# A change to a kernel

A Trainium2 kernel in raw Bass. Each change is traced through the code before it is run; then its result is given, and at the end why.

## The inputs

From the reference program:

~~~python
D_MODEL = 1024
BATCH = 1
SEQ = 512
DEPTH = 1
DEC_BATCH = 8
DEC_SEQ = 4
PAST_LEN = 512
PAGE_SIZE = 128
ATTN_W = D_MODEL // 2
POOL_W = D_MODEL - ATTN_W
HEAD_DIM = 64
QK_HEAD = 2 * HEAD_DIM
VAL_DIM = 2 * HEAD_DIM
N_HEADS = ATTN_W // VAL_DIM
QK_W = N_HEADS * QK_HEAD
POOL_WINDOWS = (2, 4, 8, 16)
N_POOL_GROUPS = len(POOL_WINDOWS)
POOL_GROUP_W = POOL_W // N_POOL_GROUPS
POOL_BUF = max(POOL_WINDOWS) - 1
IN_W = POOL_W + 2 * QK_W + N_HEADS * VAL_DIM
MIX_W = POOL_W + N_HEADS * VAL_DIM
N_EXPERTS = 32
TOP_K = 4
D_FF = D_MODEL
SWIGLU_LIMIT = 7.0
SWIGLU_ALPHA = 1.702
EXPERT_BLOCK = 128
Q_BLOCK = 128
RMS_EPS = 1e-6
NEG_INF = -1e30
kernel_name = 'hymba_pool_diffattn_moe_step'
_drawn_inputs = setup_inputs
def setup_inputs(seed: int = 0) -> dict:
    key = jax.random.key(seed)
    ks = jax.random.split(key, 26)
    f32 = jnp.float32
    n_pages = PAST_LEN // PAGE_SIZE
    n_used = DEC_BATCH * n_pages
    n_phys = n_used + max(1, n_used // 4)
    def nrm(k, shape, s):
        return jax.random.normal(k, shape, f32) * s
    page_table = jax.random.permutation(ks[5], n_phys)[:n_used].reshape(DEC_BATCH, n_pages).astype(jnp.int32)
    return {
        'x_prompt': nrm(ks[0], (BATCH, SEQ, D_MODEL), 1.0),
        'x_sample': nrm(ks[1], (DEC_BATCH, DEC_SEQ, D_MODEL), 1.0),
        'state_pool': nrm(ks[2], (DEPTH, DEC_BATCH, POOL_BUF, POOL_W), 1.0),
        'cache_k': nrm(ks[3], (DEPTH, n_phys, PAGE_SIZE, N_HEADS, QK_HEAD), 1.0),
        'cache_v': nrm(ks[4], (DEPTH, n_phys, PAGE_SIZE, N_HEADS, VAL_DIM), 1.0),
        'page_table': page_table,
        'norm1_g': 1.0 + nrm(ks[6], (DEPTH, D_MODEL), 0.02),
        'w_in': nrm(ks[7], (DEPTH, D_MODEL, IN_W), D_MODEL ** -0.5),
        'pool_w': nrm(ks[8], (DEPTH, N_POOL_GROUPS, POOL_GROUP_W, POOL_GROUP_W), POOL_GROUP_W ** -0.5),
        'pool_scale': 1.0 + nrm(ks[9], (DEPTH, POOL_W), 0.1),
        'lambda_q1': nrm(ks[10], (DEPTH, HEAD_DIM), 0.1),
        'lambda_k1': nrm(ks[11], (DEPTH, HEAD_DIM), 0.1),
        'lambda_q2': nrm(ks[12], (DEPTH, HEAD_DIM), 0.1),
        'lambda_k2': nrm(ks[13], (DEPTH, HEAD_DIM), 0.1),
        'subln_g': 1.0 + nrm(ks[14], (DEPTH, VAL_DIM), 0.02),
        'w_out': nrm(ks[15], (DEPTH, MIX_W, D_MODEL), MIX_W ** -0.5),
        'norm2_g': 1.0 + nrm(ks[16], (DEPTH, D_MODEL), 0.02),
        'router_w': nrm(ks[17], (DEPTH, D_MODEL, N_EXPERTS), D_MODEL ** -0.5),
        'router_b': nrm(ks[18], (DEPTH, N_EXPERTS), 0.01),
        'w1': nrm(ks[19], (DEPTH, N_EXPERTS, D_MODEL, 2 * D_FF), D_MODEL ** -0.5),
        'b1': nrm(ks[20], (DEPTH, N_EXPERTS, 2 * D_FF), 0.01),
        'w2': nrm(ks[21], (DEPTH, N_EXPERTS, D_FF, D_MODEL), D_FF ** -0.5),
        'b2': nrm(ks[22], (DEPTH, N_EXPERTS, D_MODEL), 0.01),
        'normf_g': 1.0 + nrm(ks[23], (D_MODEL,), 0.02),
    }
def setup_inputs(seed=0):
    import zlib
    import numpy as np
    out = dict(_drawn_inputs(seed))
    spreads = {}
    factors = {'lambda_q1': 3.948, 'b1': 8.0, 'b2': 8.0, 'normf_g': 2.903}
    for name, (base, spread) in spreads.items():
        noise = np.random.default_rng([zlib.crc32(name.encode()), seed]).standard_normal(out[name].shape)
        drawn = base * np.exp(spread * noise) if base else spread * noise
        out[name] = jnp.asarray(drawn.astype(out[name].dtype))
    for name, factor in factors.items():
        out[name] = (out[name] * factor).astype(out[name].dtype)
    return out
~~~

## The kernel

This version passes the check below. Parts that the changes do not touch are left out, as marked.

~~~python
import math
from contextlib import ExitStack
import numpy as np
import concourse.bass as bass
from concourse import mybir
ALU = mybir.AluOpType
ACT = mybir.ActivationFunctionType
F32 = mybir.dt.float32
F32R = mybir.dt.float32r
I32 = mybir.dt.int32
U32 = mybir.dt.uint32
AX = mybir.AxisListType.X
P = 128
D = 1024
SEQ = 512
NB = 8
NS = 4
NTOK = SEQ + NB * NS
TILES = [(0, 128), (128, 128), (256, 128), (384, 128), (512, 32)]
NT = len(TILES)
H = 4
HD = 64
PAST = 512
PAGES = 4
POOLW = 512
BUF = 15
NE = 32
TOPK = 4
KT = D // P
EPS = 1e-6
LAMBDA_INIT = 0.2
LIMIT = 7.0
GATED_TOP = 7.0 / (1.0 + math.exp(-1.702 * 7.0))
WINDOWS = (2, 4, 8, 16)
SLOPES = [2.0 ** (-8.0 * (h + 1) / H) for h in range(H)]
MASKED = 1e34
RAW, RAW_OWN, RING = 6, 4, 4
CH = 2048
W1C, W2C = 8, 4
PER = W1C + W2C
PRO = 12
TABLE = NE + 3
SPARE = NE + 2
UNUSED = 65536.0
A_V, A_QT, A_KT, A_DIST = 0, 2560, 4736, 6912
A_KN, A_BAND, A_US = 8000, 10560, 12352
A_XN, A_SQ1 = 8000, 9024
A_P, A_A, A_AT, A_ON, A_SQ = 8000, 10048, 11072, 12096, 12608
A_S, A_PT = 10240, 11328
A_H, A_XG, A_OH = 0, 5120, 6144
A_ACT, A_L, A_RAW = 7168, 8192, 9216
A_G2, A_H2T, A_SQ2, A_RW = 8192, 6144, 9216, 5120
A_RT, A_TRI, A_CUM = 5376, 5888, 10240
A_LAM, A_GSUB = 12864, 13120
ARENA = 13312
FINAL = (4, 0, 1, 2, 3)
SLOT_H = (0, 1, 3, 4, 2)
C_ID, C_IOTA = 0, 128
C_TOK = C_IOTA + 640
C_NEGM, C_M0, C_M1, C_SLOPE = C_TOK + 5, C_TOK + 6, C_TOK + 7, C_TOK + 8
C_EYE = C_TOK + 9
C_EPS = C_EYE + NE
NCONST = C_EPS + 1
# ... lines 64 to 110 left out
UNITS = units()
LAST_UNIT = [max(i for i, u in enumerate(UNITS) if u[0] == c) + 1 for c in range(8)]
def build(nc, a):
# ... lines 114 to 117 left out
    h2_dram = nc.dram_tensor("h2_rows", [NTOK, D], F32).ap()
    y_dram = nc.dram_tensor("expert_rows", [NTOK * TOPK, D], F32).ap()
    with ExitStack() as ctx:
        def sb(name, shape, dt=F32):
            return ctx.enter_context(nc.sbuf_tensor(name, shape, dt))
        def sem(name):
            return ctx.enter_context(nc.semaphore(name))
# ... lines 125 to 129 left out
        ar = sb("arena", [P, ARENA])
# ... lines 131 to 134 left out
        st = sb("stats", [P, 64])
# ... lines 136 to 150 left out
        ps = ctx.enter_context(nc.psum_tensor("ps", [P, 8, 512], F32))
        def A(at, *shape):
            n = int(np.prod(shape))
            v = ar[:, at:at + n]
            if len(shape) == 2:
                v = v.rearrange("p (a b) -> p a b", a=shape[0])
            if len(shape) == 3:
                v = v.rearrange("p (a b c) -> p a b c", a=shape[0], b=shape[1])
            return v
        ident = cst[:, C_ID:C_ID + P]
# ... lines 161 to 163 left out
        before = A(A_CUM, NT + 1, NE)
        tri, ones = A(A_TRI, P), A(A_TRI + P, P)
        iota = cst[:, C_IOTA:C_IOTA + 640]
        v_nat, q_t, k_t = A(A_V, NT, 512), A(A_QT, H, NTOK), A(A_KT, H, NTOK)
# ... lines 168 to 176 left out
        page = raw[:, 0:3, :].rearrange("p s (a n) -> p (s a) n", a=4)
        kt_s, q_blk = raw[:, 3, 0:1024].rearrange("p (a n) -> p a n", a=2), raw[:, 3, 1024:2048].rearrange("p (a n) -> p a n", a=32)
        pr = A(A_P, 4, 512)
        aa, at_sb = A(A_A, 2, 512), A(A_AT, 2, 512)
        o_nat, o_sq = A(A_ON, 512), A(A_SQ, 512)
        s_smp, p_t = A(A_S, 2, 544), A(A_PT, 2, 5, 64)
        p_cols = A(A_PT, 2 * 5 * 64 + 32)
        h_res, xg = A(A_H, NT, D), A(A_XG, D)
        onehot = t_hi[:, 0:NT, 3 * P:4 * P]
        vals_c = t_hi[:, NT, 3 * P:3 * P + 2 * NT].rearrange("p (t b) -> p t b", b=2)
# ... lines 187 to 195 left out
        choices += [y[:, i:i + 2, :].rearrange("p s n -> p (s n)").bitcast(F32) for y, i in ((hi, 0), (hi, 2), (lo, 0))]
        def y_fin(t):
            return raw[:, t // 2, D * (t % 2):D * (t % 2) + D]
        def sample_cols(y, t):
            return y[:, 4:8, 512 + 16 * t:528 + 16 * t].rearrange("p h (b q) -> p h b q", q=NS)
        def every_32(src):
            return src.rearrange("p h (b x) -> p h b x", x=32)[:, :, :, 0:NS]
# ... lines 203 to 214 left out
        s_dve, s_act_c, s_pool_c = sem("dve_chain"), sem("act_chain"), sem("pool_chain")
# ... lines 216 to 218 left out
        s_d, s_de, s_po, s_ph, s_pl = sem("pool_diff"), sem("pool_diff_out"), sem("pool_lin"), sem("pool_hi"), sem("pool_lo")
        s_sc, s_sb, s_mx, s_e = sem("scores_done"), sem("scores_biased"), sem("max_done"), sem("exp_done")
        s_a, s_atr, s_ate, s_pv = sem("weights_done"), sem("weights_transposed"), sem("weights_t_out"), sem("pv_done")
        s_oc = sem("o_copied")
        s_os, s_or, s_on, s_ot, s_oh_, s_ol = (sem(n) for n in ("o_squares", "o_root", "o_normed", "o_transposed", "o_hi", "o_lo"))
        s_pg = [sem(f"pages_loaded{i}") for i in range(3)]
        s_qb, s_kp, s_kc, s_sss = sem("q_blocks"), sem("pages_used"), sem("page_t_out"), sem("sample_scores")
        s_smx, s_se, s_sa, s_ptr, s_pe = (sem(n) for n in ("sample_max", "sample_exp", "sample_weights", "sample_wt", "sample_wt_out"))
        s_xr, s_w, s_he = [sem(f"x_reloaded{i}") for i in range(3)], sem("w_out_unit"), sem("h_unit")
        s_n2, s_r2, s_h2, s_h2d, s_h2t, s_h2e, s_lg, s_lge = (sem(n) for n in ("n2_squares", "n2_root", "h2_done", "h2_stored", "h2_transposed", "h2t_out", "router_done", "logits_out"))
        s_gm, s_ge, s_sel, s_rk, s_tab = sem("gate_max"), sem("gate_exp"), sem("selected"), sem("ranks"), sem("tables_done")
# ... lines 230 to 247 left out
        def first(m):
            return PRO + W1C + PER * (m - 1)
        def second(m):
            return PRO + W1C + PER * m + W1C
        EXTRA = PRO + PER * NE
# ... lines 253 to 402 left out
        def _(pool):
# ... lines 404 to 431 left out
            def reload_x(t, signal):
                src, r = x_in[t]
                n = TILES[t][1]
                pool.dma_start(h_res[0:n, SLOT_H[t], :], src[r:r + n, :]).then_inc(signal, 16)
            reload_x(0, s_xr[0])
            reload_x(1, s_xr[0])
            pool.wait_ge(s_qb, 2)
            pool.wait_ge(s_sss, NB * H)
            reload_x(2, s_xr[1])
            reload_x(3, s_xr[1])
            pool.dma_start(g2, a["norm2_g"].to_broadcast([P, D])).then_inc(s_late2, 16)
            pool.dma_start(rbias, a["router_b"].to_broadcast([P, NE])).then_inc(s_late2, 16)
# ... lines 444 to 523 left out
        def _(act_e):
            def gate_exp(t):
                n = TILES[t][1]
                act_e.wait_ge(s_gm, t + 1)
                act_e.activation(gate[0:n, t, :], top[0:n, 0:4], ACT.Exp, bias=st[0:n, 44:45], accum_out=st[0:n, 45:46]).then_inc(s_ge, 1)
# ... lines 529 to 598 left out
            def o_root(i, n):
                act_e.wait_ge(s_os, i + 1)
                act_e.activation(st[0:n, 28:32], st[0:n, 28:32], ACT.Sqrt, scale=1.0 / P, bias=eps[0:n]).then_inc(s_or, 1)
            def o_hi(i):
                act_e.wait_ge(s_ot, i + 1)
                src = ps[:, 7, :].rearrange("p (h c) -> p h c", c=P)
                if i < 4:
                    act_e.activation(t_hi[:, 4:8, P * i:P * i + P], src, ACT.Copy).then_inc(s_oh_, 1)
                else:
                    act_e.activation(sample_cols(t_hi, i - 4), every_32(src), ACT.Copy).then_inc(s_oh_, 1)
            def weights_t(i):
                nk = P * (i // 4 + 1)
                act_e.wait_ge(s_atr, i + 1)
                if i >= 2:
                    act_e.wait_ge(s_pv, i - 1)
                act_e.activation(at_sb[:, i % 2, 0:nk], ps[:, 4 + i % 2, 0:nk], ACT.Copy).then_inc(s_ate, 1)
            for i in range(17):
                if i < 16:
                    nk = P * (i // 4 + 1)
                    act_e.wait_ge(s_mx, i + 1)
                    for c in range(2):
                        w = pr[:, 2 * (i % 2) + c, 0:nk]
                        e = act_e.activation(w, w, ACT.Exp, bias=st[:, 20 + 2 * (i % 2) + c:21 + 2 * (i % 2) + c],
                                             accum_out=st[:, 24 + 2 * (i % 2) + c:25 + 2 * (i % 2) + c])
                    e.then_inc(s_e, 1)
                if i >= 1:
                    weights_t(i - 1)
                    if i >= 6 and i % 4 == 2:
                        o_root(i // 4 - 1, P)
                    if i >= 8 and i % 4 == 0:
                        o_hi(i // 4 - 2)
            o_root(3, P)
            act_e.wait_ge(s_ust, 32)
            def sample_exp(t):
                act_e.wait_ge(s_smx, t + 1)
                act_e.activation(s_smp[:, t, :], s_smp[:, t, :], ACT.Exp, bias=st[:, 32 + t:33 + t], accum_out=st[:, 34 + t:35 + t]).then_inc(s_se, 1)
            for m in range(NB * H):
                act_e.wait_ge(s_kp, m + 1)
                if m >= 2:
                    act_e.wait_ge(s_sss, m - 1)
                act_e.activation(kt_s[:, m % 2, :], ps[:, m % 3, :], ACT.Copy).then_inc(s_kc, 1)
                if m == 5:
                    o_hi(3)
                if m == 20:
                    sample_exp(0)
            sample_exp(1)
            start = Chunks(PRO, 0)
            def norm2_sums(t):
                n = TILES[t][1]
                act_e.wait_ge(s_he, 4 * t + 4)
                act_e.activation(sq2[0:n, :], h_res[0:n, SLOT_H[t], :], ACT.Square, accum_out=st[0:n, 36 + t:37 + t]).then_inc(s_n2, 1)
                act_e.wait_ge(s_n2, t + 1)
                act_e.activation(st[0:n, 36 + t:37 + t], st[0:n, 36 + t:37 + t], ACT.Sqrt, scale=1.0 / D, bias=eps[0:n]).then_inc(s_r2, 1)
            def h2_out(t):
                n = TILES[t][1]
                act_e.wait_ge(s_h2t, t + 1)
                if t >= 2:
                    act_e.wait_ge(s_lg, t - 1)
                src = ps[:, 0:2, :].rearrange("p b (k c) -> p (b k) c", c=P)[:, :, 0:n]
                act_e.activation(h2_t[:, t % 2, :].rearrange("p (k c) -> p k c", c=P)[:, :, 0:n], src, ACT.Copy).then_inc(s_h2e, 1)
            o_root(4, P)
            norm2_sums(0)
            norm2_sums(1)
            o_hi(4)
            norm2_sums(2)
            h2_out(0)
            o_root(5, P)
            norm2_sums(3)
            o_hi(5)
            h2_out(1)
            gate_exp(0)
            h2_out(2)
            gate_exp(1)
            act_e.activation(st[:, 60:61], eps, ACT.Sqrt)
            norm2_sums(4)
            act_e.activation(st[:, 61:62], eps, ACT.Exp)
            h2_out(3)
            h2_out(4)
            gate_exp(2)
            gate_exp(3)
            gate_exp(4)
            def expert_hi(ck, j):
                act_e.wait_ge(s_pc, ck.number(j) - PRO - RING + 1)
                split_hi(ck.raw_slot(j), ck.slot(j), ck.loaded(j))
# ... lines 683 to 777 left out
        def _(v):
            chain = [0]
            def link(ins):
                chain[0] += 1
                ins.then_inc(s_dve, 1)
                v.wait_ge(s_dve, chain[0])
# ... lines 784 to 840 left out
            def o_squares(i):
                if i > 0:
                    v.wait_ge(s_ot, i)
                v.tensor_copy(o_nat, ps[:, 6, :]).then_inc(s_oc, 1)
                v.wait_ge(s_oc, i + 1)
                link(v.tensor_tensor(o_sq, o_nat, o_nat, ALU.mult))
                v.tensor_reduce(st[:, 28:32], o_sq.rearrange("p (h c) -> p h c", c=P), AX, ALU.add).then_inc(s_os, 1)
            def o_norm(i):
                ov = o_nat.rearrange("p (h c) -> p h c", c=P)
                v.wait_ge(s_or, i + 1)
                link(v.reciprocal(st[:, 28:32], st[:, 28:32]))
                link(v.tensor_tensor(ov, ov, st[:, 28:32].unsqueeze(2).to_broadcast([P, 4, P]), ALU.mult))
                v.tensor_tensor(ov, ov, gsub.unsqueeze(1).to_broadcast([P, 4, P]), ALU.mult).then_inc(s_on, 1)
            def o_lo(i):
                v.wait_ge(s_oh_, i + 1)
                src = ps[:, 7, :].rearrange("p (h c) -> p h c", c=P)
                if i < 4:
                    v.tensor_tensor(t_lo[:, 4:8, P * i:P * i + P], src, t_hi[:, 4:8, P * i:P * i + P].bitcast(F32), ALU.subtract).then_inc(s_ol, 1)
                else:
                    v.tensor_tensor(sample_cols(t_lo, i - 4), every_32(src), sample_cols(t_hi, i - 4).bitcast(F32), ALU.subtract).then_inc(s_ol, 1)
            def bias_max(i):
                qt, h = i // 4, i % 4
                nk = P * (qt + 1)
                v.wait_ge(s_sc, i + 1)
                p2 = 2 * (i % 2)
                for c in range(2):
                    e = v.scalar_tensor_tensor(out=pr[:, p2 + c, 0:nk], in0=dist[:, 384 - P * qt:384 - P * qt + nk], scalar=-SLOPES[h],
                                               in1=ps[:, p2 + c, 0:nk], op0=ALU.mult, op1=ALU.add)
                e.then_inc(s_sb, 1)
                v.wait_ge(s_sb, i + 1)
                v.tensor_reduce(st[:, 20 + p2:22 + p2], pr[:, p2:p2 + 2, 0:nk], AX, ALU.max, negate=True).then_inc(s_mx, 1)
            def weights(i):
# ... lines 873 to 883 left out
            def sample_queries():
                v.wait_ge(s_qb, 1)
                for h in range(H):
                    for c in range(2):
                        rows = slice(HD * c, HD * c + HD)
                        dst = q_blk.rearrange("p (b h) n -> p b h n", h=H)[rows, :, h, 8 * h + 4 * c:8 * h + 4 * c + 4]
                        last = v.tensor_copy(dst, q_t[rows, h, 512:544].rearrange("p (b q) -> p b q", q=NS))
                last.then_inc(s_qb, 1)
            v.wait_ge(s_outp, 16 * 5)
            v.wait_ge(s_ust, 32)
            bias_max(0)
            for i in range(16):
                if i + 1 < 16:
                    bias_max(i + 1)
                weights(i)
                if i == 2:
                    sample_queries()
                if i % 4 == 1 and i >= 5:
                    v.wait_ge(s_pv, i - 1)
                    o_squares(i // 4 - 1)
                if i % 4 == 2 and i >= 6:
                    o_norm(i // 4 - 1)
                if i % 4 == 0 and i >= 8:
                    o_lo(i // 4 - 2)
            o_lo(2)
            v.wait_ge(s_pv, 16)
            o_squares(3)
            o_norm(3)
            o_lo(3)
            def sample_softmax(t):
                v.wait_ge(s_sss, 16 * (t + 1))
                v.scalar_tensor_tensor(out=s_smp[:, t, 0:512], in0=dist_s[:, 0:512], scalar=cst[:, C_SLOPE:C_SLOPE + 1],
                                       in1=ps[:, 4 + t, :], op0=ALU.mult, op1=ALU.add)
                link(v.scalar_tensor_tensor(out=s_smp[:, t, 512:544], in0=dist_s[:, 512 + 32 * t:544 + 32 * t], scalar=cst[:, C_SLOPE:C_SLOPE + 1],
                                            in1=ps[:, 3 + 3 * t, 0:32], op0=ALU.mult, op1=ALU.add))
                v.tensor_reduce(st[:, 32 + t:33 + t], s_smp[:, t, :], AX, ALU.max, negate=True).then_inc(s_smx, 1)
                v.wait_ge(s_se, t + 1)
                link(v.reciprocal(st[:, 34 + t:35 + t], st[:, 34 + t:35 + t]))
                link(v.tensor_tensor(st[:, 34 + t:35 + t], st[:, 34 + t:35 + t], st[:, 18:19], ALU.mult))
                v.tensor_scalar(s_smp[:, t, :], s_smp[:, t, :], st[:, 34 + t:35 + t], None, ALU.mult).then_inc(s_sa, 1)
            def sample_weights(t):
                v.wait_ge(s_ptr, t + 1)
                v.wait_ge(s_pcz, 1)
                w = ps[:, 0 + t, :].rearrange("p (k x c q) -> p k x c q", k=4, c=2, q=NS)
                for k in range(4):
                    e = v.tensor_copy(p_t[:, t, k, :].rearrange("p (x q) -> p x q", q=NS), w[:, k, :, 0, :])
                wn = ps[0:32, 2 + 3 * t, 0:P].rearrange("p (x c q) -> p x c q", c=2, q=NS)
                pn = p_t[0:32, t, 4, :].rearrange("p (x q) -> p x q", q=NS)
                link(v.tensor_copy(pn, wn[:, :, 0, :]))
                for k in range(4):
                    v.tensor_tensor(p_t[:, t, k, :].rearrange("p (x q) -> p x q", q=NS), p_t[:, t, k, :].rearrange("p (x q) -> p x q", q=NS), w[:, k, :, 1, :], ALU.add)
                v.tensor_tensor(pn, pn, wn[:, :, 1, :], ALU.add).then_inc(s_pe, 1)
            def residual(t, chunks=range(4)):
                n = TILES[t][1]
                v.wait_ge(s_xr[t // 2], 16 if t == 4 else 32)
                for c in chunks:
                    i = 4 * t + c
                    v.wait_ge(s_w, i + 1)
                    dst = h_res[0:n, SLOT_H[t], 256 * c:256 * c + 256]
                    v.tensor_tensor(dst, ps[0:n, 3 + i % 2, 0:256], dst, ALU.add).then_inc(s_he, 1)
            def norm2(t):
                n = TILES[t][1]
                v.wait_ge(s_r2, t + 1)
                link(v.reciprocal(st[0:n, 36 + t:37 + t], st[0:n, 36 + t:37 + t]))
                if t >= 2:
                    v.wait_ge(s_h2t, t - 1)
                    v.wait_ge(s_h2d, 16 * (t - 1))
                v.scalar_tensor_tensor(out=h2[0:n, t % 2, :], in0=h_res[0:n, SLOT_H[t], :], scalar=st[0:n, 36 + t:37 + t], in1=g2[0:n, :],
                                       op0=ALU.mult, op1=ALU.mult).then_inc(s_h2, 1)
# ... lines 953 to 974 left out
                v.tensor_scalar(gate[0:n, t, :], gate[0:n, t, :], st[0:n, 46:47], None, ALU.mult).then_inc(s_sel, 1)
            sample_softmax(0)
            sample_softmax(1)
            sample_weights(0)
            residual(0)
            v.wait_ge(s_kp, NB * H + 4 * H)
            o_squares(4)
            o_norm(4)
            sample_weights(1)
            residual(1)
            start = Chunks(PRO, 0)
            v.wait_ge(s_late2, 64)
            v.memset(before[:, 0, :], 0.0)
            link(v.memset(sel, 0.0))
            norm2(0)
            o_lo(4)
            residual(2)
            norm2(1)
            v.wait_ge(s_kp, 2 * NB * H)
            o_squares(5)
            o_norm(5)
            residual(3)
            o_lo(5)
            norm2(2)
            choose(0)
            residual(4, (0, 1))
            norm2(3)
            choose(1)
            residual(4, (2, 3))
            norm2(4)
            choose(2)
            choose(3)
            choose(4)
            v.wait_ge(s_rk, 1)
# ... lines 1009 to 1129 left out
        def _(pe):
# ... lines 1131 to 1206 left out
            def scores(i):
                qt, h = i // 4, i % 4
                nk = P * (qt + 1)
                if i >= 2:
                    pe.wait_ge(s_sb, i - 1)
                for c in range(2):
                    rows = slice(HD * c, HD * c + HD)
                    last = pe.matmul(ps[:, 2 * (i % 2) + c, 0:nk], q_t[rows, h, P * qt:P * qt + P], k_t[rows, h, 0:nk], start=True, stop=True)
                last.then_inc(s_sc, 1)
            def o_transposes(i, n):
                pe.wait_ge(s_on, i + 1)
                if i:
                    pe.wait_ge(s_ol, i)
                for h in range(H):
                    last = pe.transpose(ps[:, 7, P * h:P * h + n], o_nat[0:n, P * h:P * h + P], ident[0:n, 0:n])
                last.then_inc(s_ot, 1)
            pe.wait_ge(s_pl, 4)
            scores(0)
            scores(1)
            for i in range(17):
                if i < 16:
                    if i + 2 < 16:
                        scores(i + 2)
                    pe.wait_ge(s_a, i + 1)
                    if i >= 2:
                        pe.wait_ge(s_ate, i - 1)
                    for k in range(i // 4 + 1):
                        last = pe.transpose(ps[:, 4 + i % 2, P * k:P * k + P], aa[:, i % 2, P * k:P * k + P], ident)
                    last.then_inc(s_atr, 1)
                if i >= 1:
                    qt, h = (i - 1) // 4, (i - 1) % 4
                    if h == 0 and qt:
                        pe.wait_ge(s_oc, qt)
                    if h == 2 and qt:
                        o_transposes(qt - 1, P)
                    pe.wait_ge(s_ate, i)
                    for k in range(qt + 1):
                        last = pe.matmul(ps[:, 6, P * h:P * h + P], at_sb[:, (i - 1) % 2, P * k:P * k + P], v_nat[:, k, P * h:P * h + P], start=k == 0, stop=k == qt)
                    last.then_inc(s_pv, 1)
            def page_transposes(m):
                b, h = m // H, m % H
                if h == 0:
                    pe.wait_ge(s_pg[b % 3], 64 * (b // 3 + 1))
                if m >= 3:
                    pe.wait_ge(s_kc, m - 2)
                for k in range(PAGES):
                    last = pe.transpose(ps[:, m % 3, P * k:P * k + P], page[:, PAGES * (b % 3) + k, P * h:P * h + P], ident)
                last.then_inc(s_kp, 1)
            pe.wait_ge(s_qb, 2)
            pe.wait_ge(s_sb, 16)
            pe.wait_ge(s_ate, 16)
            page_transposes(0)
            for m in range(NB * H):
                b, h = m // H, m % H
                if m == 5:
                    o_transposes(3, P)
                if m + 1 < NB * H:
                    page_transposes(m + 1)
                pe.wait_ge(s_kc, m + 1)
                rows = slice(32 * (b % 4), 32 * (b % 4) + 32)
                pe.matmul(ps[rows, 4 + b // 4, :], q_blk[:, m, :], kt_s[:, m % 2, :], start=h == 0, stop=h == H - 1,
                          tile_position=(0, 32 * (b % 4)))
                pe.matmul(ps[rows, 3 + 3 * (b // 4), 0:32], q_blk[:, m, :], k_t[:, h, 512:544], start=h == 0, stop=h == H - 1,
                          tile_position=(0, 32 * (b % 4))).then_inc(s_sss, 1)
            def sample_transposes(t):
                pe.wait_ge(s_sa, t + 1)
                pe.wait_ge(s_kc, NB * H)
                for k in range(PAGES):
                    pe.transpose(ps[:, t, P * k:P * k + P], s_smp[:, t, P * k:P * k + P], ident)
                pe.transpose(ps[0:32, 2 + 3 * t, 0:P], s_smp[:, t, 512:544], ident).then_inc(s_ptr, 1)
            def sample_values(b):
                t, s = b // 4, NB + b
                pe.wait_ge(s_pe, t + 1)
                pe.wait_ge(s_pg[s % 3], 64 * (s // 3 + 1))
                if b % 4 == 0:
                    pe.wait_ge(s_oc, 4 + t)
                for h in range(H):
                    x = 5 * 64 * t + NS * (H * (b % 4) + h)
                    rows = slice(32 * (b % 4), 32 * (b % 4) + 32)
                    out = ps[rows, 6, P * h:P * h + P]
                    for k in range(PAGES):
                        pe.matmul(out, p_cols[:, x + 64 * k:x + 64 * k + 32], page[:, PAGES * (s % 3) + k, P * h:P * h + P],
                                  start=k == 0, stop=False, tile_position=(0, 32 * (b % 4)))
                    pe.matmul(out, p_cols[0:32, x + 256:x + 288], v_nat[0:32, 4, P * h:P * h + P],
                              start=False, stop=True, tile_position=(0, 32 * (b % 4))).then_inc(s_kp, 1)
            def out_product(t, chunks=range(4)):
                pe.wait_ge(s_ol, t + 1 if t < 4 else 6)
                for c in chunks:
                    i = 4 * t + c
                    if t == 0:
                        pe.wait_ge(s_lo, 8 + c + 1)
                    if i >= 2:
                        pe.wait_ge(s_he, i - 1)
                    w = [wv[0][(8 + c) % RING], wv[1][(8 + c) % RING]]
                    for k in range(KT):
                        last = three(ps[:, 3 + i % 2, 0:256], [y[:, k, P * t:P * t + P] for y in (t_hi, t_lo)],
                                     [y[:, k, :] for y in w], k == 0, k == KT - 1)
                    last.then_inc(s_w, 1)
            def h2_transposes(t):
                n = TILES[t][1]
                pe.wait_ge(s_h2, t + 1)
                if t >= 1:
                    pe.wait_ge(s_h2e, t)
                for k in range(KT):
                    last = pe.transpose(ps[:, k // 4, P * (k % 4):P * (k % 4) + n], h2[0:n, t % 2, P * k:P * k + P], ident[0:n, 0:n])
                last.then_inc(s_h2t, 1)
            def router(t):
                n = TILES[t][1]
                pe.wait_ge(s_h2e, t + 1)
                if t >= 2:
                    pe.wait_ge(s_lge, t - 1)
                hv = h2_t[:, t % 2, :].rearrange("p (k c) -> p k c", c=P)
                for k in range(KT):
                    last = pe.matmul(ps[0:n, 2 + 3 * (t % 2), 0:NE], hv[:, k, 0:n], rw[:, k, :], start=k == 0, stop=k == KT - 1)
                last.then_inc(s_lg, 1)
            for t in range(2):
                sample_transposes(t)
                out_product(t, (0, 1))
                sample_values(4 * t)
                out_product(t, (2, 3))
                for b in range(4 * t + 1, 4 * t + 4):
                    sample_values(b)
            o_transposes(4, P)
            out_product(2)
            pe.wait_ge(s_late2, 64)
            h2_transposes(0)
            out_product(3)
            router(0)
            o_transposes(5, P)
            h2_transposes(1)
            out_product(4, (0, 1))
            router(1)
            h2_transposes(2)
            out_product(4, (2, 3))
            router(2)
            h2_transposes(3)
            h2_transposes(4)
            router(3)
            router(4)
            pe.wait_ge(s_cum, NT)
            pe.matmul(ps[:, 0, 0:(NT + 1) * NE], ones, before.rearrange("p t e -> p (t e)"), start=True, stop=False)
# ... lines 1348 to 1452 left out
_OUTS = [
# ... lines 1454 to 1458 left out
def program(nc, shapes):
    aps = {n: nc.dram_tensor(n, s, mybir.dt.from_np(t), kind="ExternalInput").ap() for n, (s, t) in shapes.items()}
    for n, s in _OUTS:
        aps[n] = nc.dram_tensor("out_" + n, s, F32, kind="ExternalOutput").ap()
    build(nc, aps)
# ... lines 1464 to 1473 left out
~~~

## The check

Each version is built for the chip and then run in the instruction-level simulator with its race detector on. The run must end, and the outputs must be finite and agree with the reference within bounds. A version can fail by a data race, a semaphore race, a deadlock, NaN or inf, wrong values, a read of memory that it has not written, or a refusal by the build. The simulator fills memory that was never written with NaN and refuses most reads of bytes that still belong to an earlier tile.

## Change 1, to the kernel above

~~~diff
--- before.py
+++ after.py
@@ -196,6 +196,9 @@
         choices += [y[:, i:i + 2, :].rearrange("p s n -> p (s n)").bitcast(F32) for y, i in ((hi, 0), (hi, 2), (lo, 0))]
         def y_fin(t):
             return raw[:, t // 2, D * (t % 2):D * (t % 2) + D]
+        B_AT, B_PV, B_KT = 2, 3, 4
+        def o_bank(i):
+            return 5 if i < 4 else 7
         def sample_cols(y, t):
             return y[:, 4:8, 512 + 16 * t:528 + 16 * t].rearrange("p h (b q) -> p h b q", q=NS)
         def every_32(src):
@@ -223,6 +226,7 @@
         s_os, s_or, s_on, s_ot, s_oh_, s_ol = (sem(n) for n in ("o_squares", "o_root", "o_normed", "o_transposed", "o_hi", "o_lo"))
         s_pg = [sem(f"pages_loaded{i}") for i in range(3)]
         s_qb, s_kp, s_kc, s_sss = sem("q_blocks"), sem("pages_used"), sem("page_t_out"), sem("sample_scores")
+        s_nk = sem("new_key_scores")
         s_smx, s_se, s_sa, s_ptr, s_pe = (sem(n) for n in ("sample_max", "sample_exp", "sample_weights", "sample_wt", "sample_wt_out"))
         s_xr, s_w, s_he = [sem(f"x_reloaded{i}") for i in range(3)], sem("w_out_unit"), sem("h_unit")
         s_n2, s_r2, s_h2, s_h2d, s_h2t, s_h2e, s_lg, s_lge = (sem(n) for n in ("n2_squares", "n2_root", "h2_done", "h2_stored", "h2_transposed", "h2t_out", "router_done", "logits_out"))
@@ -437,6 +441,7 @@
             reload_x(1, s_xr[0])
             pool.wait_ge(s_qb, 2)
             pool.wait_ge(s_sss, NB * H)
+            pool.wait_ge(s_nk, 1)
             reload_x(2, s_xr[1])
             reload_x(3, s_xr[1])
             pool.dma_start(g2, a["norm2_g"].to_broadcast([P, D])).then_inc(s_late2, 16)
@@ -601,47 +606,51 @@
                 act_e.activation(st[0:n, 28:32], st[0:n, 28:32], ACT.Sqrt, scale=1.0 / P, bias=eps[0:n]).then_inc(s_or, 1)
             def o_hi(i):
                 act_e.wait_ge(s_ot, i + 1)
-                src = ps[:, 7, :].rearrange("p (h c) -> p h c", c=P)
+                src = ps[:, o_bank(i), :].rearrange("p (h c) -> p h c", c=P)
                 if i < 4:
                     act_e.activation(t_hi[:, 4:8, P * i:P * i + P], src, ACT.Copy).then_inc(s_oh_, 1)
                 else:
                     act_e.activation(sample_cols(t_hi, i - 4), every_32(src), ACT.Copy).then_inc(s_oh_, 1)
+            def exponents(i):
+                nk = P * (i // 4 + 1)
+                act_e.wait_ge(s_mx, i + 1)
+                for c in range(2):
+                    w = pr[:, 2 * (i % 2) + c, 0:nk]
+                    e = act_e.activation(w, w, ACT.Exp, bias=st[:, 20 + 2 * (i % 2) + c:21 + 2 * (i % 2) + c],
+                                         accum_out=st[:, 24 + 2 * (i % 2) + c:25 + 2 * (i % 2) + c])
+                e.then_inc(s_e, 1)
             def weights_t(i):
                 nk = P * (i // 4 + 1)
                 act_e.wait_ge(s_atr, i + 1)
                 if i >= 2:
                     act_e.wait_ge(s_pv, i - 1)
-                act_e.activation(at_sb[:, i % 2, 0:nk], ps[:, 4 + i % 2, 0:nk], ACT.Copy).then_inc(s_ate, 1)
-            for i in range(17):
-                if i < 16:
-                    nk = P * (i // 4 + 1)
-                    act_e.wait_ge(s_mx, i + 1)
-                    for c in range(2):
-                        w = pr[:, 2 * (i % 2) + c, 0:nk]
-                        e = act_e.activation(w, w, ACT.Exp, bias=st[:, 20 + 2 * (i % 2) + c:21 + 2 * (i % 2) + c],
-                                             accum_out=st[:, 24 + 2 * (i % 2) + c:25 + 2 * (i % 2) + c])
-                    e.then_inc(s_e, 1)
-                if i >= 1:
-                    weights_t(i - 1)
-                    if i >= 6 and i % 4 == 2:
-                        o_root(i // 4 - 1, P)
-                    if i >= 8 and i % 4 == 0:
-                        o_hi(i // 4 - 2)
-            o_root(3, P)
+                act_e.activation(at_sb[:, i % 2, 0:nk], ps[:, B_AT, 0:nk], ACT.Copy).then_inc(s_ate, 1)
+            def page_t(m):
+                act_e.wait_ge(s_kp, m + 1)
+                if m >= 2:
+                    act_e.wait_ge(s_sss, m - 1)
+                act_e.activation(kt_s[:, m % 2, :], ps[:, B_KT, :], ACT.Copy).then_inc(s_kc, 1)
+            page_t(0)
+            page_t(1)
+            for i in range(16):
+                exponents(i)
+                if i < 15:
+                    page_t(2 * i + 2)
+                weights_t(i)
+                if i < 15:
+                    page_t(2 * i + 3)
+                if i >= 5 and i % 4 == 1:
+                    o_root(i // 4 - 1, P)
+                if i >= 7 and i % 4 == 3:
+                    o_hi(i // 4 - 1)
             act_e.wait_ge(s_ust, 32)
             def sample_exp(t):
                 act_e.wait_ge(s_smx, t + 1)
                 act_e.activation(s_smp[:, t, :], s_smp[:, t, :], ACT.Exp, bias=st[:, 32 + t:33 + t], accum_out=st[:, 34 + t:35 + t]).then_inc(s_se, 1)
-            for m in range(NB * H):
-                act_e.wait_ge(s_kp, m + 1)
-                if m >= 2:
-                    act_e.wait_ge(s_sss, m - 1)
-                act_e.activation(kt_s[:, m % 2, :], ps[:, m % 3, :], ACT.Copy).then_inc(s_kc, 1)
-                if m == 5:
-                    o_hi(3)
-                if m == 20:
-                    sample_exp(0)
+            sample_exp(0)
             sample_exp(1)
+            o_root(3, P)
+            o_hi(3)
             start = Chunks(PRO, 0)
             def norm2_sums(t):
                 n = TILES[t][1]
@@ -656,25 +665,25 @@
                     act_e.wait_ge(s_lg, t - 1)
                 src = ps[:, 0:2, :].rearrange("p b (k c) -> p (b k) c", c=P)[:, :, 0:n]
                 act_e.activation(h2_t[:, t % 2, :].rearrange("p (k c) -> p k c", c=P)[:, :, 0:n], src, ACT.Copy).then_inc(s_h2e, 1)
-            o_root(4, P)
             norm2_sums(0)
             norm2_sums(1)
-            o_hi(4)
+            o_root(4, P)
             norm2_sums(2)
             h2_out(0)
-            o_root(5, P)
-            norm2_sums(3)
-            o_hi(5)
             h2_out(1)
             gate_exp(0)
+            gate_exp(1)
+            o_root(5, P)
+            o_hi(4)
             h2_out(2)
-            gate_exp(1)
+            o_hi(5)
+            norm2_sums(3)
+            gate_exp(2)
+            h2_out(3)
             act_e.activation(st[:, 60:61], eps, ACT.Sqrt)
             norm2_sums(4)
             act_e.activation(st[:, 61:62], eps, ACT.Exp)
-            h2_out(3)
             h2_out(4)
-            gate_exp(2)
             gate_exp(3)
             gate_exp(4)
             def expert_hi(ck, j):
@@ -841,7 +850,7 @@
             def o_squares(i):
                 if i > 0:
                     v.wait_ge(s_ot, i)
-                v.tensor_copy(o_nat, ps[:, 6, :]).then_inc(s_oc, 1)
+                v.tensor_copy(o_nat, ps[:, B_PV if i < 4 else 6, :]).then_inc(s_oc, 1)
                 v.wait_ge(s_oc, i + 1)
                 link(v.tensor_tensor(o_sq, o_nat, o_nat, ALU.mult))
                 v.tensor_reduce(st[:, 28:32], o_sq.rearrange("p (h c) -> p h c", c=P), AX, ALU.add).then_inc(s_os, 1)
@@ -853,7 +862,7 @@
                 v.tensor_tensor(ov, ov, gsub.unsqueeze(1).to_broadcast([P, 4, P]), ALU.mult).then_inc(s_on, 1)
             def o_lo(i):
                 v.wait_ge(s_oh_, i + 1)
-                src = ps[:, 7, :].rearrange("p (h c) -> p h c", c=P)
+                src = ps[:, o_bank(i), :].rearrange("p (h c) -> p h c", c=P)
                 if i < 4:
                     v.tensor_tensor(t_lo[:, 4:8, P * i:P * i + P], src, t_hi[:, 4:8, P * i:P * i + P].bitcast(F32), ALU.subtract).then_inc(s_ol, 1)
                 else:
@@ -865,7 +874,7 @@
                 p2 = 2 * (i % 2)
                 for c in range(2):
                     e = v.scalar_tensor_tensor(out=pr[:, p2 + c, 0:nk], in0=dist[:, 384 - P * qt:384 - P * qt + nk], scalar=-SLOPES[h],
-                                               in1=ps[:, p2 + c, 0:nk], op0=ALU.mult, op1=ALU.add)
+                                               in1=ps[:, c, 0:nk], op0=ALU.mult, op1=ALU.add)
                 e.then_inc(s_sb, 1)
                 v.wait_ge(s_sb, i + 1)
                 v.tensor_reduce(st[:, 20 + p2:22 + p2], pr[:, p2:p2 + 2, 0:nk], AX, ALU.max, negate=True).then_inc(s_mx, 1)
@@ -892,30 +901,27 @@
             v.wait_ge(s_outp, 16 * 5)
             v.wait_ge(s_ust, 32)
             bias_max(0)
+            sample_queries()
             for i in range(16):
                 if i + 1 < 16:
                     bias_max(i + 1)
                 weights(i)
-                if i == 2:
-                    sample_queries()
+                if i % 4 == 0 and i >= 4:
+                    v.wait_ge(s_pv, i)
+                    o_squares(i // 4 - 1)
                 if i % 4 == 1 and i >= 5:
-                    v.wait_ge(s_pv, i - 1)
-                    o_squares(i // 4 - 1)
-                if i % 4 == 2 and i >= 6:
                     o_norm(i // 4 - 1)
-                if i % 4 == 0 and i >= 8:
-                    o_lo(i // 4 - 2)
-            o_lo(2)
+                if i % 4 == 3 and i >= 7:
+                    o_lo(i // 4 - 1)
             v.wait_ge(s_pv, 16)
             o_squares(3)
-            o_norm(3)
-            o_lo(3)
             def sample_softmax(t):
                 v.wait_ge(s_sss, 16 * (t + 1))
+                v.wait_ge(s_nk, 1)
                 v.scalar_tensor_tensor(out=s_smp[:, t, 0:512], in0=dist_s[:, 0:512], scalar=cst[:, C_SLOPE:C_SLOPE + 1],
-                                       in1=ps[:, 4 + t, :], op0=ALU.mult, op1=ALU.add)
+                                       in1=ps[:, 6 + t, :], op0=ALU.mult, op1=ALU.add)
                 link(v.scalar_tensor_tensor(out=s_smp[:, t, 512:544], in0=dist_s[:, 512 + 32 * t:544 + 32 * t], scalar=cst[:, C_SLOPE:C_SLOPE + 1],
-                                            in1=ps[:, 3 + 3 * t, 0:32], op0=ALU.mult, op1=ALU.add))
+                                            in1=ps[:, B_AT, 32 * t:32 * t + 32], op0=ALU.mult, op1=ALU.add))
                 v.tensor_reduce(st[:, 32 + t:33 + t], s_smp[:, t, :], AX, ALU.max, negate=True).then_inc(s_smx, 1)
                 v.wait_ge(s_se, t + 1)
                 link(v.reciprocal(st[:, 34 + t:35 + t], st[:, 34 + t:35 + t]))
@@ -975,34 +981,35 @@
                 v.tensor_scalar(gate[0:n, t, :], gate[0:n, t, :], st[0:n, 46:47], None, ALU.mult).then_inc(s_sel, 1)
             sample_softmax(0)
             sample_softmax(1)
+            o_norm(3)
+            residual(0)
+            o_lo(3)
             sample_weights(0)
-            residual(0)
-            v.wait_ge(s_kp, NB * H + 4 * H)
-            o_squares(4)
-            o_norm(4)
-            sample_weights(1)
-            residual(1)
             start = Chunks(PRO, 0)
             v.wait_ge(s_late2, 64)
             v.memset(before[:, 0, :], 0.0)
             link(v.memset(sel, 0.0))
             norm2(0)
-            o_lo(4)
+            residual(1)
+            sample_weights(1)
+            norm2(1)
+            v.wait_ge(s_kp, NB * H + 4 * H)
+            o_squares(4)
             residual(2)
-            norm2(1)
+            o_norm(4)
+            norm2(2)
+            choose(0)
+            choose(1)
             v.wait_ge(s_kp, 2 * NB * H)
             o_squares(5)
             o_norm(5)
+            o_lo(4)
             residual(3)
             o_lo(5)
-            norm2(2)
-            choose(0)
-            residual(4, (0, 1))
             norm2(3)
-            choose(1)
-            residual(4, (2, 3))
+            choose(2)
+            residual(4)
             norm2(4)
-            choose(2)
             choose(3)
             choose(4)
             v.wait_ge(s_rk, 1)
@@ -1207,70 +1214,84 @@
             def scores(i):
                 qt, h = i // 4, i % 4
                 nk = P * (qt + 1)
-                if i >= 2:
-                    pe.wait_ge(s_sb, i - 1)
+                if i >= 1:
+                    pe.wait_ge(s_sb, i)
                 for c in range(2):
                     rows = slice(HD * c, HD * c + HD)
-                    last = pe.matmul(ps[:, 2 * (i % 2) + c, 0:nk], q_t[rows, h, P * qt:P * qt + P], k_t[rows, h, 0:nk], start=True, stop=True)
+                    last = pe.matmul(ps[:, c, 0:nk], q_t[rows, h, P * qt:P * qt + P], k_t[rows, h, 0:nk], start=True, stop=True)
                 last.then_inc(s_sc, 1)
+            def weight_transposes(i):
+                pe.wait_ge(s_a, i + 1)
+                if i >= 1:
+                    pe.wait_ge(s_ate, i)
+                for k in range(i // 4 + 1):
+                    last = pe.transpose(ps[:, B_AT, P * k:P * k + P], aa[:, i % 2, P * k:P * k + P], ident)
+                last.then_inc(s_atr, 1)
             def o_transposes(i, n):
                 pe.wait_ge(s_on, i + 1)
                 if i:
                     pe.wait_ge(s_ol, i)
                 for h in range(H):
-                    last = pe.transpose(ps[:, 7, P * h:P * h + n], o_nat[0:n, P * h:P * h + P], ident[0:n, 0:n])
+                    last = pe.transpose(ps[:, o_bank(i), P * h:P * h + n], o_nat[0:n, P * h:P * h + P], ident[0:n, 0:n])
                 last.then_inc(s_ot, 1)
-            pe.wait_ge(s_pl, 4)
-            scores(0)
-            scores(1)
-            for i in range(17):
-                if i < 16:
-                    if i + 2 < 16:
-                        scores(i + 2)
-                    pe.wait_ge(s_a, i + 1)
-                    if i >= 2:
-                        pe.wait_ge(s_ate, i - 1)
-                    for k in range(i // 4 + 1):
-                        last = pe.transpose(ps[:, 4 + i % 2, P * k:P * k + P], aa[:, i % 2, P * k:P * k + P], ident)
-                    last.then_inc(s_atr, 1)
-                if i >= 1:
-                    qt, h = (i - 1) // 4, (i - 1) % 4
-                    if h == 0 and qt:
-                        pe.wait_ge(s_oc, qt)
-                    if h == 2 and qt:
-                        o_transposes(qt - 1, P)
-                    pe.wait_ge(s_ate, i)
-                    for k in range(qt + 1):
-                        last = pe.matmul(ps[:, 6, P * h:P * h + P], at_sb[:, (i - 1) % 2, P * k:P * k + P], v_nat[:, k, P * h:P * h + P], start=k == 0, stop=k == qt)
-                    last.then_inc(s_pv, 1)
+            def values(i):
+                qt, h = i // 4, i % 4
+                if h == 0 and qt:
+                    pe.wait_ge(s_oc, qt)
+                if h == 1 and qt:
+                    o_transposes(qt - 1, P)
+                pe.wait_ge(s_ate, i + 1)
+                for k in range(qt + 1):
+                    last = pe.matmul(ps[:, B_PV, P * h:P * h + P], at_sb[:, i % 2, P * k:P * k + P], v_nat[:, k, P * h:P * h + P], start=k == 0, stop=k == qt)
+                last.then_inc(s_pv, 1)
             def page_transposes(m):
                 b, h = m // H, m % H
                 if h == 0:
                     pe.wait_ge(s_pg[b % 3], 64 * (b // 3 + 1))
-                if m >= 3:
-                    pe.wait_ge(s_kc, m - 2)
+                if m >= 1:
+                    pe.wait_ge(s_kc, m)
                 for k in range(PAGES):
-                    last = pe.transpose(ps[:, m % 3, P * k:P * k + P], page[:, PAGES * (b % 3) + k, P * h:P * h + P], ident)
+                    last = pe.transpose(ps[:, B_KT, P * k:P * k + P], page[:, PAGES * (b % 3) + k, P * h:P * h + P], ident)
                 last.then_inc(s_kp, 1)
-            pe.wait_ge(s_qb, 2)
-            pe.wait_ge(s_sb, 16)
-            pe.wait_ge(s_ate, 16)
-            page_transposes(0)
-            for m in range(NB * H):
+            def sample_scores(m):
                 b, h = m // H, m % H
-                if m == 5:
-                    o_transposes(3, P)
                 if m + 1 < NB * H:
                     page_transposes(m + 1)
+                if m == 0:
+                    pe.wait_ge(s_qb, 2)
                 pe.wait_ge(s_kc, m + 1)
                 rows = slice(32 * (b % 4), 32 * (b % 4) + 32)
-                pe.matmul(ps[rows, 4 + b // 4, :], q_blk[:, m, :], kt_s[:, m % 2, :], start=h == 0, stop=h == H - 1,
-                          tile_position=(0, 32 * (b % 4)))
-                pe.matmul(ps[rows, 3 + 3 * (b // 4), 0:32], q_blk[:, m, :], k_t[:, h, 512:544], start=h == 0, stop=h == H - 1,
+                pe.matmul(ps[rows, 6 + b // 4, :], q_blk[:, m, :], kt_s[:, m % 2, :], start=h == 0, stop=h == H - 1,
                           tile_position=(0, 32 * (b % 4))).then_inc(s_sss, 1)
+            def new_key_scores():
+                pe.wait_ge(s_ate, 16)
+                for m in range(NB * H):
+                    b, h = m // H, m % H
+                    rows = slice(32 * (b % 4), 32 * (b % 4) + 32)
+                    last = pe.matmul(ps[rows, B_AT, 32 * (b // 4):32 * (b // 4) + 32], q_blk[:, m, :], k_t[:, h, 512:544], start=h == 0, stop=h == H - 1,
+                                     tile_position=(0, 32 * (b % 4)))
+                last.then_inc(s_nk, 1)
+            pe.wait_ge(s_pl, 4)
+            scores(0)
+            page_transposes(0)
+            scores(1)
+            sample_scores(0)
+            sample_scores(1)
+            for i in range(16):
+                if i + 2 < 16:
+                    scores(i + 2)
+                if i >= 1:
+                    values(i - 1)
+                if i < 15:
+                    sample_scores(2 * i + 2)
+                weight_transposes(i)
+                if i < 15:
+                    sample_scores(2 * i + 3)
+            values(15)
+            new_key_scores()
             def sample_transposes(t):
                 pe.wait_ge(s_sa, t + 1)
-                pe.wait_ge(s_kc, NB * H)
+                pe.wait_ge(s_smx, 2)
                 for k in range(PAGES):
                     pe.transpose(ps[:, t, P * k:P * k + P], s_smp[:, t, P * k:P * k + P], ident)
                 pe.transpose(ps[0:32, 2 + 3 * t, 0:P], s_smp[:, t, 512:544], ident).then_inc(s_ptr, 1)
@@ -1290,6 +1311,8 @@
                     pe.matmul(out, p_cols[0:32, x + 256:x + 288], v_nat[0:32, 4, P * h:P * h + P],
                               start=False, stop=True, tile_position=(0, 32 * (b % 4))).then_inc(s_kp, 1)
             def out_product(t, chunks=range(4)):
+                if t == 0:
+                    pe.wait_ge(s_oc, 4)
                 pe.wait_ge(s_ol, t + 1 if t < 4 else 6)
                 for c in chunks:
                     i = 4 * t + c
@@ -1305,6 +1328,8 @@
             def h2_transposes(t):
                 n = TILES[t][1]
                 pe.wait_ge(s_h2, t + 1)
+                if t == 0:
+                    pe.wait_ge(s_pe, 2)
                 if t >= 1:
                     pe.wait_ge(s_h2e, t)
                 for k in range(KT):
@@ -1319,29 +1344,35 @@
                 for k in range(KT):
                     last = pe.matmul(ps[0:n, 2 + 3 * (t % 2), 0:NE], hv[:, k, 0:n], rw[:, k, :], start=k == 0, stop=k == KT - 1)
                 last.then_inc(s_lg, 1)
-            for t in range(2):
-                sample_transposes(t)
-                out_product(t, (0, 1))
-                sample_values(4 * t)
-                out_product(t, (2, 3))
-                for b in range(4 * t + 1, 4 * t + 4):
-                    sample_values(b)
-            o_transposes(4, P)
+            out_product(0)
+            o_transposes(3, P)
+            sample_transposes(0)
+            out_product(1)
+            sample_transposes(1)
+            for b in range(4):
+                sample_values(b)
             out_product(2)
             pe.wait_ge(s_late2, 64)
             h2_transposes(0)
-            out_product(3)
+            sample_values(4)
             router(0)
+            sample_values(5)
+            h2_transposes(1)
+            sample_values(6)
+            router(1)
+            sample_values(7)
+            o_transposes(4, P)
+            out_product(3, (0, 1))
+            h2_transposes(2)
+            out_product(3, (2, 3))
             o_transposes(5, P)
-            h2_transposes(1)
+            router(2)
             out_product(4, (0, 1))
-            router(1)
-            h2_transposes(2)
-            out_product(4, (2, 3))
-            router(2)
             h2_transposes(3)
+            out_product(4, (2,))
+            router(3)
+            out_product(4, (3,))
             h2_transposes(4)
-            router(3)
             router(4)
             pe.wait_ge(s_cum, NT)
             pe.matmul(ps[:, 0, 0:(NT + 1) * NE], ones, before.rearrange("p t e -> p (t e)"), start=True, stop=False)
~~~

### Trace

1. The diff, in order.
 - New names `B_AT, B_PV, B_KT = 2, 3, 4` and `o_bank(i)` (5 for i<4, else 7). New semaphore `s_nk`.
 - Pool: `wait_ge(s_nk, 1)` before `reload_x(2)`.
 - ACT: `exponents`, `weights_t` (bank 2) and `page_t` (bank 4) are interleaved. `o_root`, `o_hi`, `norm2_sums`, `h2_out` and `gate_exp` are reordered.
 - DVE: `o_squares` reads bank 3 for i<4. `bias_max` reads banks 0 and 1. `sample_queries` is earlier. `sample_softmax` reads banks 6+t and 2. The tail is reordered.
 - PE: scores use single banks 0/1, page work is woven into the 16 trips, and `new_key_scores` is separate. Waits are added on `s_smx` 2, `s_oc` 4 and `s_pe` 2. The tail is reordered.

2. Score banks. `scores(i)` waits `s_sb` i. `bias_max(i-1)` raises `s_sb` to i after reading both banks. In trip i, `scores(i+2)` needs `s_sb` i+2, which `bias_max(i+1)` gives at the head of DVE trip i. DVE reaches that before `weights(i)`, so no cycle forms. At trip 13, `scores(15)` needs 15, from `bias_max(14)`. The end closes too.

3. Page pipeline, first trips. `page_transposes(0)` fills bank 4 and `page_t(0)` empties it (`s_kc` 1). `sample_scores(0)` first issues `page_transposes(1)`, which waits `s_kc` 1, then waits `s_qb` 2 and multiplies. `page_t(1)` gives `s_kc` 2. In `sample_scores(1)`, `page_transposes(2)` waits 2.
 Trip 0: `sample_scores(2)` wants `s_kc` 3 before `page_transposes(3)`. `page_t(2)` follows `exponents(0)`, which needs only `bias_max(0)`. `weight_transposes(0)` then lets `weights_t(0)` run, followed by `page_t(3)`.
 Trip 7: the requirement is `s_kc` 17, from `page_t(16)` after `exponents(7)`. Trip 14 runs m=30 and 31, and ACT trip 14 runs `page_t(30)` and `page_t(31)`. Totals are 32 on both sides.
 The two `kt_s` halves are guarded by `s_sss` m-1.

4. Weight bank 2. `weight_transposes(i)` waits `s_ate` i, so the prior evacuation is done. `values(i-1)` waits `s_ate` i. `at_sb` reuse waits `s_pv` i-1. Bank 3 at a new qt waits `s_oc` qt. DVE at i=4 waits `s_pv` 4, reached by `values(3)` in PE trip 4, before `weight_transposes(4)`; `weights(4)` precedes this wait on DVE. No loop.

5. Does the per-block normalisation cycle? `values(5)`, in PE trip 6, waits `s_on` 1. DVE trip 5 runs `o_norm(0)` after `s_or` 1, and ACT issues `o_root(0)` at the end of trip 5, needing only PE trip 5. `o_hi(0)` and `o_lo(0)` come in trip 7. `o_transposes(1)`, in trip 10, needs `s_ol` 1. `o_squares(1)` at i=8 needs `s_ot` 1, given in trip 6. Every edge points backwards.

6. Accumulation bits. The Trainium skill (PSUM) says a starting matmul clears bits, not data, over bank × quadrant. In `new_key_scores`, b=0 and b=4 share a quadrant of bank 2 with columns 0:32 and 32:64; b=0's four-head group ends before b=4's starts, so its data stays. In banks 6/7 each quadrant carries one group at a time, and bank 3's head groups are sequential.

7. `s_sss` formerly fired on the new-key matmul; now it precedes those reads of `q_blk` and `k_t`. `reload_x(3)` covers slot 4 (columns 4096 to 5120), inside q_t and k_t; Pool's `s_nk` wait stands before it, and `g2`, `rbias` follow on that queue. `s_smp` (10240 to 11328) overlaps `aa` and `at_sb`. DVE waits `s_nk` 1, which PE reaches after `values(15)`, so the readers have finished. Whether an omitted load reuses raw slot 3 on `s_sss` alone is not printed.

8. Bank reuse after attention. `out_product(0)` uses banks 3 and 4: `s_oc` 4 covers bank 3's reader, and `s_kc` 32, awaited in `sample_scores(31)`, covers bank 4's. `sample_transposes` write banks 0, 1, 2 and 5. `s_smx` 2 covers 0 to 2. Bank 5 was read by `o_lo(3)`: before `sample_transposes(1)`, `out_product(1)` at i=7 waits `s_he` 6. DVE's sixth `s_he` comes from `residual(1)`, after `o_lo(3)`, which itself waited for `o_hi(3)`. Closed.
 `h2_transposes(0)` overwrites banks 0 and 1 after `s_pe` 2. The routers' banks 2 and 5 follow the same wait. `sample_values` in bank 6 needs `s_pe`, after both softmaxes. Bank 7 in `o_transposes(4)` follows `s_on` 5.

9. Does `before` clobber samples? It is at 10240 to 10432, inside `s_smp[:,0]`. DVE zeroes it after `sample_weights(0)`, whose `s_ptr` 1 means PE has read t=0. `s_smp[:,1]` starts at 10784. Safe. `p_t` ends at 12000, below `o_nat` at 12096.

10. Tail deadlock trace.
 - `out_product(0)`/`residual(0)`: `o_norm(3)` precedes and needs `o_root(3)`, after `sample_exp(1)`. `o_transposes(3)` then releases `o_hi(3)`.
 - `out_product(1)` i=6 needs `s_he` 5. DVE passes `sample_weights(0)` (transposed already) and `norm2(0)` (ACT after `o_hi(3)`).
 - `out_product(2)` i=10 needs `s_he` 9. DVE needs `s_kp` 48; `sample_values(0..3)` precede on PE. `norm2(1)` needs `s_he` 8, done.
 - `norm2(2)` needs `s_h2t` 1; PE gives it after `out_product(2)`. `choose(0)` and `choose(1)` need routers 0 and 1, and `gate_exp(0)` and `gate_exp(1)` follow `h2_out(1)`. PE gets there without DVE beyond `norm2(1)` and `o_squares(4)`.
 - `s_kp` 64 comes before `o_transposes(4)`. `o_squares(5)` needs `s_ot` 5; available. `o_root(5)` precedes `o_hi(4)`.
 - `out_product(3, (2,3))` needs `s_he` 13 and 14 from `residual(3)`. `o_transposes(5)` then frees `o_hi(5)`, `o_lo(5)`. `norm2_sums(3)` follows `s_he` 16.
 - `choose(2)` needs router 2, before `out_product(4)`, and `gate_exp(2)`. `residual(4)` needs `s_w` 17 to 20. i=18 and 19 want `s_he` 17 and 18. `norm2_sums(4)` follows 20 and frees `h2_transposes(4)`. No cycle is found; `choose`'s body is omitted.

11. Early starts. `page_transposes(0)` writes bank 4 after only `s_pl` 4 and `s_pg[0]`, and `page_t(0)` writes `kt_s` in raw slot 3 without the old `s_qb` 2 wait. Is either still read? Earlier users (the linear stage among them) are left out. Printed lines show scores taking banks 0 to 3 on the same `s_pl` 4, which gives no proof for bank 4 or raw slot 3. This stays an open data-race possibility, not a finding. Later `sample_scores` in banks 6 and 7 wait `s_qb` 2, after DVE's `s_outp` wait.

12. Legality: ACT and DVE read PSUM, PE writes it, Pool touches no PSUM; `s_nk` has one increment.

13. No printed line yields a certain fault. The riskiest checked access is bank 5 in `sample_transposes(1)`, closed by `s_he` 6. The unproved one is the early write to bank 4 and raw slot 3; a race there would be the likeliest failure. The forecast is a pass.

Verdict before the run: it passes the check (chance of passing: 66 in 100).

### Result

The version failed with a data race.

~~~text
RaceCondition: Single-core race (core 0)
READ(arena) without proper synchronization with prior op WRITE(arena) which is DVE instruction #238, but this READ is only synchronized with DVE instructions through #230.
Prior Instruction I-2629 : DVE TensorTensor wait:S[dve_chain]>=80 out=[dt.float32@arena_set+11648:[[13312, 128], [1, 64]]] in=[dt.float32@arena_set+11648:[[13312, 128], [1, 64]], dt.float32@ps_set+516:[[4096, 128], [8, 16], [1, 4]]] op=AluOpType.add 
Current Instruction I-5129 :  PE Matmult out=[dt.float32@ps_set+265344:[[4096, 32], [1, 128]]] in=[dt.float32@arena_set+2176:[[13312, 32], [1, 128]], dt.float32@arena_set+11620:[[13312, 32], [1, 32]]] start_tensor_calc=False stop_tensor_calc=True tile_size=(32, 32) tile_position=(0, 64)  update:S[pages_used]++1
~~~

## Trying a fix

The message names a PE read of columns 11620 to 11651, unordered against a DVE write of columns 11648 to 11711. The write is the `ALU.add` for k=0 in `sample_weights(1)`: 11328 + 320 = 11648. In `sample_values(2)` at h=1, x is 36, so the stationary slice `p_cols[0:32, x + 256:x + 288]` starts at 11620 and runs four columns into `p_t[:, 1, 0, :]`. Later slices for t=0 run up to 28 columns in. The old DVE order put `v.wait_ge(s_kp, NB * H + 4 * H)` before `sample_weights(1)`; the change moved that wait behind it and `norm2(1)`. A repair must hold all DVE writes of `p_t[:, 1]` until `sample_values(3)` ends. Moving the wait covers the copies too and keeps the 32-column tiles. The t=1 slices meet no later half.

~~~diff
--- before.py
+++ after.py
@@ -992,7 +992,7 @@
             norm2(0)
             residual(1)
+            v.wait_ge(s_kp, NB * H + 4 * H)
             sample_weights(1)
             norm2(1)
-            v.wait_ge(s_kp, NB * H + 4 * H)
             o_squares(4)
             residual(2)
~~~

The count 48 is reached only when all t=0 value products have ended, so every spilling read precedes the t=1 writes. PE gets there with `s_pe` 1, `s_sa` 2 and the `s_he` counts of `residual(1)`, all given before the wait; the kernel before the change waited for 48 before any `norm2`, so its page loads need none. The new risk is a second race further on, in the reordered tail or in left-out code. Chance of passing: 80 in 100.

The patched version passed the check.

The pass confirms that holding back `sample_weights(1)` closes the race. It was not run on a chip. The patch really orders the two accesses, although by the printed code no value that is kept depended on their order. It gives up the overlap of `sample_weights(1)` and `norm2(1)` with the t=0 value products. "must hold all DVE writes" is false: t=0 slices reach only k=0 of t=1, and starting t=1 at least 28 columns later would serve too, with 96 columns free before `o_nat`.

## Why change 1 failed

For t=0, PE waits for `s_pe` only to 1. Before the change a second guard stood beside the DVE wait: PE issued `sample_transposes(1)` after all four t=0 `sample_values`, so `s_ptr` 2 followed their reads. The change reversed that order as well.

On a chip (not run) the printed code points to the checker alone: the four columns feed rows 28 to 31 of the 32-row block, which `every_32` discards, and t=1's data is not altered.

The trace in hindsight. Step 9 went wrong. It closed the region with "`p_t` ends at 12000, below `o_nat` at 12096", testing only outer neighbours; 12000 is the end of `p_cols`, while `p_t` ends at 11968. The seam between t=0 and t=1 inside the region was never expanded. Step 10 noted `sample_values(0..3)` giving `s_kp` 48, but checked that wait only for deadlock, not for what it had guarded. Its sentence that PE reaches routers 0 and 1 "without DVE beyond `norm2(1)` and `o_squares(4)`" is also false: `out_product(2)` stands before them and waits for `s_he` 9 and 10 from `residual(2)`. This closes no cycle, since `residual(2)` comes before `norm2(2)` and `choose(0)` on DVE.

Step 13's "No printed line yields a certain fault" was false for the same reason. It ranked bank 4 and raw slot 3, left open in step 11, as the likeliest race. The message names neither, and the patched version passes with those accesses untouched.

To carry over. When a reorder moves a producer ahead of a wait, list every read that wait used to follow, and expand the full width of each operand slice, including columns whose results are thrown away, across the seam to the next buffer half.
